# A change to a kernel

A Trainium2 kernel in raw Bass. Each change is traced through the code before it is run; then its result is given, and at the end why.

## The inputs

From the reference program:

~~~python
D_MODEL = 1024
BATCH = 1
SEQ = 128
DEPTH = 2
DEC_BATCH = 1
DEC_SEQ = 128
PAST_LEN = 128
GRID_W = 64
EPS = 1e-6
ROPE_BASE = 10000.0
QBLOCK = 128
H_A = 4
DH_A = 64
DV_A = 2 * DH_A
W_A = H_A * DV_A
C_B = 512
SHORT_K = 3
H_EMB = 33
H_FFN = 64
H_FAST_DECAY = 0.3
H_SLOW_DECAY = 1.5
H_TARGET = 1e-2
H_C = 4
DK_C = 64
DV_C = 128
W_C = H_C * DV_C
CHUNK = 128
N_EXPERTS = 16
N_GROUPS = 4
EXP_PER_GROUP = N_EXPERTS // N_GROUPS
TOP_K = 2
D_FF = 512
SPLIT_SIZES = (H_A * 2 * DH_A, H_A * 2 * DH_A, W_A, 3 * C_B, H_C * DK_C, H_C * DK_C, W_C, W_C)
D_IN = 2 * H_A * 2 * DH_A + W_A + 3 * C_B + 2 * H_C * DK_C + 2 * W_C
kernel_name = 'hybrid_diffattn_hyena_retnet_groupmoe_prefix'
~~~

The reference program's inputs, by name, type and shape:

~~~text
x_prompt: float32 [1, 128, 1024]
x_sample: float32 [1, 128, 1024]
cache_attn_k: float32 [1, 2, 128, 4, 128]
cache_attn_v: float32 [1, 2, 128, 4, 128]
state_retention: float32 [1, 2, 2, 4, 64, 128]
c: float32 [1, 1024]
c_ctx: float32 [1024]
w_ada: float32 [2, 1024, 6144]
b_ada: float32 [2, 6144]
norm1_g: float32 [2, 1024]
norm2_g: float32 [2, 1024]
final_g: float32 [1024]
w_in: float32 [2, 1024, 4608]
attn_lambda: float32 [2, 4, 64]
attn_subln_g: float32 [2, 128]
hy_conv_w: float32 [2, 3, 1536]
hy_conv_b: float32 [2, 1536]
hy_f_w1: float32 [2, 33, 64]
hy_f_b1: float32 [2, 64]
hy_f_w2: float32 [2, 64, 64]
hy_f_b2: float32 [2, 64]
hy_f_w3: float32 [2, 64, 1024]
hy_skip: float32 [2, 512]
ret_decay_exp: float32 [2, 2, 4]
w_branch_a: float32 [2, 512, 1024]
w_branch_b: float32 [2, 512, 1024]
w_branch_c: float32 [2, 512, 1024]
w_gate: float32 [2, 1024, 3072]
b_gate: float32 [2, 3072]
w_out: float32 [2, 1024, 1024]
w_router: float32 [1024, 16]
b_router: float32 [16]
moe_w1: float32 [2, 16, 1024, 512]
moe_w3: float32 [2, 16, 1024, 512]
moe_w2: float32 [2, 16, 512, 1024]
~~~

## The kernel

This version passes the check below. Parts that the changes do not touch are left out, as marked.

~~~python
import math
from contextlib import ExitStack
import numpy as np
import concourse.bass as bass
from concourse import mybir
F32 = mybir.dt.float32
ALU = mybir.AluOpType
ACT = mybir.ActivationFunctionType
AX = mybir.AxisListType
P = 128
D = 1024
DEPTH = 2
SEQ = 128
GROUPS = 2
TOK = GROUPS * SEQ
KT = D // P
EPS = 1e-6
GRID_W = 64
ROPE_BASE = 10000.0
H_A, DH_A, DV_A = 4, 64, 128
C_B = 512
SHORT_K = 3
H_EMB, H_FFN = 33, 64
# ... lines 24 to 29 stand in the diff
ROUND = 12582912.0
SIN_EDGE = 3.1415925
PIECE = 2048
SLOTS = 8
W_IN_ORDER = [1536 + 256 * i for i in range(6)] + [3072, 3328, 3584, 3840, 0, 256, 512, 768,
                                                   1024, 1280, 4096, 4352]
# ... lines 36 to 42 stand in the diff
    at, out = 0, {}
    for name, n in parts:
# ... lines 45 to 56 left out
SHD, N_SHD = columns(("final", 8), ("router", 128), ("b_router", 16), ("cond", 16))
def constant_columns():
# ... lines 59 to 72 left out
    row, col = (i // GRID_W).astype(np.float32), (i % GRID_W).astype(np.float32)
# ... lines 74 to 101 left out
    one = np.ones((P, 1))
# ... lines 103 to 105 left out
    put("df", np.maximum(d, 0))
    put("db", np.maximum(-d, 0))
    put("mf", d >= 0)
    put("mb", d <= 0)
# ... lines 110 to 121 stand in the diff
        s_probs_ready = sem("probs_ready")
        s_amixT_ready = sem("amixT_ready")
# ... lines 124 to 129 left out
        s_bank_free = [sem(f"bank_free{b}") for b in range(8)]
# ... lines 131 to 135 left out
        s_decay_exp = sem("decay_exp")
        s_decay_ln = sem("decay_ln")
# ... lines 138 to 151 stand in the diff
        s_hid = [sem(f"hid{n}") for n in range(3)]
        s_hid_arg = sem("hid_arg")
# ... lines 154 to 178 left out
        s_qa_copied = sem("qa_copied")
# ... lines 180 to 190 left out
        s_stored = sem("stored")
        s_stores_read = sem("stores_read")
# ... lines 193 to 199 left out
        s_vector_link = sem("vector_link")
        s_vr_copied = sem("vr_copied")
        s_weights_in = [sem(f"weights_in{slot}") for slot in range(SLOTS)]
        s_weights_used = sem("weights_used")
        s_x_in = sem("x_in")
# ... lines 205 to 216 left out
        def sb(name, *shape):
            return ctx.enter_context(nc.sbuf_tensor(name, list(shape), F32))
        ring = sb("ring", P, SLOTS, PIECE)
        cst = sb("cst", P, N_CST)
        shd = sb("shd", P, N_SHD)
        par = sb("par", P, N_PAR)
        x = sb("x", P, KT, TOK)
        h = sb("h", P, KT, TOK)
# ... lines 225 to 234 stand in the diff
        filt = sb("filt", P, 3, C_B)
        zt = sb("zt", P, C_B)
        ysp = sb("ysp", P, 2, C_B)
        tmp = sb("tmp", P, C_B)
# ... lines 239 to 249 left out
        ones = sb("ones", P, P)
        zeros = sb("zeros", P, P)
        modT = sb("modT", P, 48, 2)
        amp = sb("amp", P, 2, 8, 2)
        condT = sb("condT", P, 8, 32)
# ... lines 255 to 261 stand in the diff
            sm[:, 0:12], sm[:, 16:28], sm[:, 32:44], sm[:, 48:56], sm[:, 64:68], sm[:, 72:96],
            sm[:, 100:101], sm[:, 104:105])
# ... lines 264 to 267 left out
        arg = sm[:, 432:560]
        red = sm[:, 560:592]
# ... lines 270 to 278 stand in the diff
        def R(name, rows=P):
# ... lines 280 to 282 left out
        ident = C("ident")
# ... lines 284 to 287 left out
        def g_cols(g):
            return slice(g * SEQ, (g + 1) * SEQ)
# ... lines 290 to 305 stand in the diff
            pool.dma_start(shd[:, :], shared).then_inc(s_shared_in, 16)
            pool.memset(condT[:, :, :], 0.0).then_inc(s_cond_zero, 1)
            pool.memset(ones[:, :], 1.0).then_inc(s_ones_set, 1)
            pool.memset(zeros[:, :], 0.0).then_inc(s_zeros_set, 1)
            for layer in range(DEPTH):
                if layer:
                    pool.wait_ge(s_params_used, layer - 1 + 1)
                pool.dma_start(par[:, :], params[layer, :, :]).then_inc(s_params_in, 16)
                if layer == 0:
                    pool.dma_start(x[:, :, :], x_in).then_inc(s_x_in, 16)
                pool.dma_start(kc[:, :, :], k_cache[layer]).then_inc(s_cache_in, 16)
                pool.dma_start(vc[:, :], v_cache[layer]).then_inc(s_cache_in, 16)
                pool.dma_start(sc[:, :, :, :], s_cache[layer]).then_inc(s_cache_in, 16)
                pool.wait_ge(s_qa_copied, 4 * layer + 4)
                pool.dma_start(k_out[layer], qk[:, 4:8, 0:SEQ]).then_inc(s_stored, 16)
# ... lines 321 to 326 left out
                pool.sem_inc(s_stores_read, 1)
            pool.wait_ge(s_y_ready, 1)
            pool.dma_start(y_out, h[:, :, :]).then_inc(s_stored, 16)
            pool.wait_ge(s_stored, 16 * (4 * DEPTH + 1))
        @block.tensor
        def _(pe):
            held = [0] * 8
            pieces = [0]
            def take(b):
                if held[b]:
                    pe.wait_ge(s_bank_free[b], held[b])
                held[b] += 1
            def piece(width):
                n = pieces[0]
                pieces[0] += 1
                pe.wait_ge(s_weights_in[n % SLOTS], 16 * (n // SLOTS + 1))
                return ring[:, n % SLOTS, :].rearrange("p (k n) -> p k n", n=width)
            def then(bank_, event):
                pe.matmul(bank_[0:32, 510:512], zeros[:, 0:32], zeros[:, 0:2], start=False, stop=False,
                          skip_group_check=True).then_inc(event, 1)
            def ada(layer, q):
                w = [piece(256) for _ in range(4)]
                take(q % 2)
                for k in range(KT):
                    for j in range(4):
                        last = pe.matmul(bank[q % 2][32 * j:32 * j + 32, 0:256], condT[:, k, :],
                                         w[j][:, k, :], start=(k == 0), stop=(k == KT - 1),
                                         skip_group_check=True)
# ... lines 355 to 538 left out
            def merge(layer):
                u = U_MERGE
                for half in range(2):
                    for branch, src, event in ((1, uc, s_yb_ready), (2, gr, s_yc_ready),
# ... lines 543 to 557 left out
                        last.then_inc(s_weights_used, 1)
                        then(bank[b], s_proj_done)
            def out_proj(layer):
                for u in range(U_OUT, N_PROJ):
# ... lines 562 to 571 left out
                    last.then_inc(s_weights_used, 1)
                    then(bank[b], s_proj_done)
            def route(layer):
                take(5)
                for g in range(GROUPS):
                    for k in range(KT):
                        if g == 0:
                            pe.wait_ge(s_h_ready_v, KT * (2 * layer + 1) + k + 1)
                            pe.wait_ge(s_h_ready_s, KT * (2 * layer + 1) + k + 1)
                        last = pe.matmul(bank[5][:, g * 16:(g + 1) * 16], h[:, k, g_cols(g)],
# ... lines 582 to 628 stand in the diff
            for layer in range(DEPTH):
                for q in range(6):
# ... lines 631 to 680 left out
                        o_norm(layer, 3)
                merge(layer)
# ... lines 683 to 698 stand in the diff
            sc_e = act_e
            links = [0]
            def link(ins):
                links[0] += 1
                ins.then_inc(s_scalar_link, 1)
                sc_e.wait_ge(s_scalar_link, links[0])
            def squares(count, source, per):
                for half in range(2):
                    if source is s_x_in:
                        sc_e.wait_ge(s_x_in, 16)
                    else:
                        sc_e.wait_ge(source, per + 2 * half + 2)
                    sc_e.activation(h[:, 4 * half:4 * half + 4, :], x[:, 4 * half:4 * half + 4, :],
                                    ACT.Square).then_inc(s_x_squared, 1)
            def norm(count, which):
                sc_e.wait_ge(s_norm_mean, count + 1)
# ... lines 715 to 717 left out
                for k in range(KT):
                    sc_e.wait_ge(s_h_scaled, KT * count + k + 1)
                    sc_e.activation(h[:, k, 0:SEQ], h[:, k, 0:SEQ], ACT.Identity,
                                    scale=amp[:, which, k, 0:1],
                                    bias=modT[:, 24 * which + k, 0:1]).then_inc(s_h_ready_s, 1)
            def o_rms(layer, j):
# ... lines 724 to 728 left out
                sc_e.activation(tmp[:, :], rinv[:, :], ACT.Sqrt).then_inc(s_o_root, 1)
# ... lines 730 to 733 left out
            for layer in range(DEPTH):
                sc_e.wait_ge(s_consts_in, 16)
                sc_e.wait_ge(s_params_in, 16 * (layer + 1))
                sc_e.activation(lgs[:, :], par[:, PAR["rde"][0]:PAR["rde_q"][1]], ACT.Exp,
                                scale=-math.log(2.0)).then_inc(s_decay_exp, 1)
# ... lines 739 to 743 left out
                for t in range(2):
                    for way, name in enumerate(("xf", "xb")):
                        sc_e.activation(xi[:, t, way, :], C(name), ACT.Exp,
                                        scale=lgm[:, 8 + 2 * t + way:9 + 2 * t + way])
# ... lines 748 to 851 left out
                def state_copy():
                    for way in range(2):
# ... lines 854 to 857 left out
                        sc_e.sem_inc(s_bank_free[4 + way], 1)
# ... lines 859 to 868 left out
                for u in (16, 17):
                    _, src, _ = unit(u)
                    t = 2 * (u - U_GR)
                    sc_e.activation(gr[:, t:t + 2, :], src, ACT.Tanh, scale=0.5).then_inc(
# ... lines 873 to 887 left out
                squares(2 * layer + 1, s_x_mixed, 4 * layer)
# ... lines 889 to 900 stand in the diff
        def _(dve):
            links = [0]
            def link(ins):
                links[0] += 1
                ins.then_inc(s_vector_link, 1)
                dve.wait_ge(s_vector_link, links[0])
            def tt(out, a, b, op):
                return dve.tensor_tensor(out, a, b, op)
            def ts(out, a, s1, op0, s2=None, op1=None):
                if op1 is None:
                    return dve.tensor_scalar(out, a, s1, None, op0)
                return dve.tensor_scalar(out, a, s1, s2, op0, op1)
            def stt(out, a, s, b, op0, op1):
                return dve.scalar_tensor_tensor(out, a, s, b, op0, op1)
            def norm(count, which):
                dve.wait_ge(s_norm_sum, count + 1)
                link(ts(rmsi[:, :], bank[4][:, 0:TOK], 1.0 / D, ALU.mult, EPS, ALU.add))
                dve.sem_inc(s_bank_free[4], 1)
                dve.sem_inc(s_norm_mean, 1)
                dve.wait_ge(s_norm_root, count + 1)
                link(dve.reciprocal(rmsi[:, :], rms[:, :]))
                for k in range(KT):
                    tt(h[:, k, :], x[:, k, :], rmsi[:, :], ALU.mult).then_inc(s_h_scaled, 1)
                    dve.wait_ge(s_h_scaled, KT * count + k + 1)
                    if which is None:
                        link(ts(h[:, k, :], h[:, k, :], H("final")[:, k:k + 1], ALU.mult))
                    else:
                        ts(h[:, k, SEQ:TOK], h[:, k, SEQ:TOK], amp[:, which, k, 1:2], ALU.mult,
                           modT[:, 24 * which + k, 1:2], ALU.add).then_inc(s_h_ready_v, 1)
# ... lines 930 to 944 left out
            for layer in range(DEPTH):
# ... lines 946 to 1153 left out
                for u in range(U_OUT, N_PROJ):
                    src, free = unit(u)
# ... lines 1156 to 1168 left out
                e_, sel_, tmp_, oh1, oh2 = (rt[:, n, :, :] for n in range(5))
                link(dve.tensor_reduce(red[:, 0:2], lg3, AX.X, ALU.max))
                link(tt(e_, lg3, per_token(red[:, 0:2]), ALU.subtract))
                dve.sem_inc(s_bank_free[5], 1)
# ... lines 1173 to 1197 left out
                gm4 = red[:, 16:24].unsqueeze(2).broadcast_to([P, 8, 4])
                gb4 = red[:, 8:16].unsqueeze(2).broadcast_to([P, 8, 4])
                link(tt(s4, s4, gm4, ALU.mult))
                link(tt(s4, s4, gb4, ALU.add))
# ... lines 1202 to 1236 stand in the diff
                        t = 2 * b + c
                        for g in range(GROUPS):
                            link(stt(x[:, t, g_cols(g)], src[:, c, g_cols(g)],
                                     modT[:, 40 + t, g:g + 1], x[:, t, g_cols(g)], ALU.mult, ALU.add))
                    dve.sem_inc(s_bank_free[b], 1)
# ... lines 1242 to 1244 left out
def lay_out(a):
    def blocks(w, c0, width):
        k = w.shape[0] // P
        return w[:, c0:c0 + width].reshape(k, P, width).transpose(1, 0, 2).reshape(P, k * width)
    pieces = []
    for l in range(DEPTH):
        pieces += [blocks(a["w_ada"][l], c, 256) for c in range(0, 6 * D, 256)]
        pieces += [blocks(a["w_in"][l], c, 256) for c in W_IN_ORDER]
        pieces += [blocks(a["w_gate"][l], c, 256) for c in range(0, 3 * D, 256)]
# ... lines 1254 to 1268 stand in the diff
    for l in range(DEPTH):
        def put(name, v):
            params[l, :v.shape[0], PAR[name][0]:PAR[name][1]] = v
# ... lines 1272 to 1288 left out
    shared = np.zeros((P, N_SHD), np.float32)
# ... lines 1290 to 1294 left out
    x_in = x.T.reshape(KT, P, TOK).transpose(1, 0, 2)
    k_cache = a["cache_attn_k"][0].transpose(0, 3, 2, 1)
    v_cache = a["cache_attn_v"][0].reshape(DEPTH, SEQ, H_A * DV_A)
    s = a["state_retention"][0]
    s_cache = np.zeros((DEPTH, P, H_C, 2, DV_C), np.float32)
# ... lines 1300 to 1306 stand in the diff
         ("s_out", (DEPTH, 2, DK_C, H_C * DV_C))]
# ... lines 1308 to 1316 left out
    for name, shape in _OUTS:
        args.append(nc.dram_tensor(name, shape, F32, kind="ExternalOutput").ap())
# ... lines 1319 to 1325 left out
~~~

## The check

Each version is built for the chip and then run in the instruction-level simulator with its race detector on. The run must end, and the outputs must be finite and agree with the reference within bounds. A version can fail by a data race, a semaphore race, a deadlock, NaN or inf, wrong values, a read of memory that it has not written, or a refusal by the build. The simulator fills memory that was never written with NaN and refuses most reads of bytes that still belong to an earlier tile. The race detector takes semaphore waits and drains, with what follows from them, as order. Queue order serves between TensorE's matmuls and transposes, except in the row-tile case below; on another engine it does not order a compute instruction's write after an earlier compute instruction's read, whatever the distance. It also counts as data races, when nothing orders them, two engines on one PSUM bank and 32-partition quadrant, reads included; two matmuls from different row tiles of one tiling mode into one bank and quadrant; and two Pool instructions in which different Q7 cores both read or both write the same 16 partitions, the cores being counted from each operand's start partition. A wait on an engine's compute instruction covers its earlier compute instructions. Most reads of SBUF or PSUM bytes last written under another tensor's name are refused, padding included.

## Change 1, to the kernel above

~~~diff
--- before.py
+++ after.py
@@ -24,6 +24,10 @@
 H_C, DK_C, DV_C = 4, 64, 128
 N_EXPERTS, N_GROUPS, EPG = 16, 4, 4
 D_FF = 512
+PAIRS = N_EXPERTS // 2
+BLOCK = 64
+MORE = 2 * TOK // (BLOCK + 1)
+OVER = (TOK - 1) // BLOCK
 BIG = 1.0e30
 TWO_PI_HI = 6.28125
 TWO_PI_LO = 2.0 * math.pi - 6.28125
@@ -36,7 +40,8 @@
 U_HY, U_QR, U_KR, U_VR, U_QA, U_KA, U_VA, U_GR, U_GATE, U_MERGE, U_OUT = (
     0, 6, 7, 8, 10, 12, 14, 16, 18, 30, 42)
 N_PROJ = 46
-ADA_PIECES = 24
+DENSE_PIECES = 64
+PIECES = DENSE_PIECES + 6 * N_EXPERTS
 def lam_init(layer):
     return 0.8 - 0.6 * math.exp(-0.3 * layer)
 def columns(*parts):
@@ -110,12 +115,44 @@
     put("zf", (SEQ - 1 - i)[:, None])
     put("zb", i[:, None])
     return c.astype(np.float32)
-def trunk_program(nc, weights, params, consts, shared, x_in, k_cache, v_cache, s_cache,
+def trunk_program(nc, weights, experts, params, consts, shared, x_in, k_cache, v_cache, s_cache,
                   y_out, k_out, v_out, s_out):
     with ExitStack() as ctx:
         def sem(name):
             return ctx.enter_context(nc.semaphore(name))
         s_act_ready = sem("act_ready")
+        s_more_in = [sem(f"more_in{n}") for n in range(2)]
+        s_chosen = sem("chosen")
+        s_ranked = sem("ranked")
+        s_tokens_turned = sem("tokens_turned")
+        s_tokens_copied = sem("tokens_copied")
+        s_tokens_copied_s = sem("tokens_copied_s")
+        s_picks = sem("picks")
+        s_scat_sum = sem("scat_sum")
+        s_scat_ready = sem("scat_ready")
+        s_gathered = sem("gathered")
+        s_hgat_lo = sem("hgat_lo")
+        s_hgat_hi = sem("hgat_hi")
+        s_act_turned = sem("act_turned")
+        s_actT_ready = sem("actT_ready")
+        s_y_sum = sem("y_sum")
+        s_y_lo = sem("y_lo")
+        s_y_hi = sem("y_hi")
+        s_combined = sem("combined")
+        s_experts_done = sem("experts_done")
+        s_more_known = sem("more_known")
+        s_more_picked = sem("more_picked")
+        s_more_used = sem("more_used")
+        s_more_gathered = sem("more_gathered")
+        s_more_hgat = sem("more_hgat")
+        s_more_ff = sem("more_ff")
+        s_more_tanh = sem("more_tanh")
+        s_more_act = sem("more_act")
+        s_more_turned = sem("more_turned")
+        s_more_actT = sem("more_actT")
+        s_more_ysum = sem("more_ysum")
+        s_more_y = sem("more_y")
+        s_more_combined = sem("more_combined")
         s_mod_rows = sem("mod_rows")
         s_mod_rows_copied = sem("mod_rows_copied")
         s_cond_zero = sem("cond_zero")
@@ -138,14 +175,9 @@
         s_decay_log = sem("decay_log")
         s_decay_one = sem("decay_one")
         s_dft_done = sem("dft_done")
-        s_expert_done = sem("expert_done")
         s_ff_sum = sem("ff_sum")
         s_ff_tanh = sem("ff_tanh")
-        s_gate_ready = sem("gate_ready")
-        s_gate_wide = sem("gate_wide")
-        s_gates_turned = sem("gates_turned")
         s_gr_tanh = sem("gr_tanh")
-        s_gt_ready = sem("gt_ready")
         s_h_ready_s = sem("h_ready_s")
         s_h_ready_v = sem("h_ready_v")
         s_h_scaled = sem("h_scaled")
@@ -225,10 +257,11 @@
         gates = sb("gates", P, 24, TOK)
         uc = sb("uc", P, 12, TOK)
         qk = sb("qk", P, 8, TOK)
-        qkr = sb("qkr", P, 4, TOK)
+        mix = sb("mix", P, 8, TOK)
+        qkr = mix[:, 0:4, :]
         va = sb("va", P, GROUPS, 512)
         vr = sb("vr", P, GROUPS, 512)
-        gr = sb("gr", P, 4, TOK)
+        gr = mix[:, 4:8, :]
         kc = sb("kc", P, H_A, SEQ)
         vc = sb("vc", P, H_A * DV_A)
         sc = sb("sc", P, H_C, 2, DV_C)
@@ -255,7 +288,8 @@
         sm = sb("sm", P, 640)
         kz = probs[:, 0, :, :]
         sout = qkr[0:64, :, :].rearrange("p a b -> p (a b)").rearrange("p (a b) -> p a b", a=2)
-        gt = sb("gt", N_EXPERTS, TOK)
+        ints = ctx.enter_context(nc.sbuf_tensor("ints", [P, 2], mybir.dt.int32))
+        cnt = sb("cnt", P, 3, OVER * N_EXPERTS)
         rt = sb("rt", P, 6, 2, N_EXPERTS)
         pair = sb("pair", P, 8, 6)
         lgs, lgu, lgm, zeta, lamv, b_half, subg, neglam = (
@@ -270,9 +304,19 @@
         hs = uc[:, 0:4, :].rearrange("p a b -> p (a b)").rearrange("p (a b) -> p a b", a=2)
         habs = uc[:, 4:8, :].rearrange("p a b -> p (a b)").rearrange("p (a b) -> p a b", a=2)
         merged = uc[:, 4:12, :]
-        th = gates[:, 0:2, :]
-        sact = gates[:, 2:4, :]
-        act = gates[:, 4:12, :]
+        def flat(a):
+            return a.rearrange("p a b -> p (a b)")
+        htok = flat(gates[:, 0:8, :]).rearrange("p (g n) -> p g n", g=2)
+        hgat = flat(gates[:, 8:12, :]).rearrange("p (k s) -> p k s", k=KT)
+        th = flat(gates[:, 12:14, :])
+        act = flat(gates[:, 14:16, :])
+        actT = [flat(gates[:, 16 + 2 * i:18 + 2 * i, :]).rearrange("p (f s) -> p f s", f=4)
+                for i in range(2)]
+        scat = [gates[:, 20 + i, :] for i in range(3)]
+        ysb = flat(uc[:, 0:4, :])
+        pick = [uc[:, 4 + i, :].rearrange("p (g s) -> p g s", g=2) for i in range(2)]
+        pickg = [uc[:, 6 + i, :].rearrange("p (g s) -> p g s", g=2) for i in range(2)]
+        more = [flat(qk[:, :, :]), flat(mix[:, :, :])]
         bank = [ctx.enter_context(nc.psum_tensor(f"bank{b}", [P, 512], F32)) for b in range(8)]
         def C(name, rows=P):
             return cst[0:rows, CST[name][0]:CST[name][1]]
@@ -290,16 +334,27 @@
         block = ctx.enter_context(nc.Block())
         @block.sync
         def _(sp):
-            def load(slot, n):
-                sp.dma_start(ring[:, slot, :], weights[n, :, :]).then_inc(s_weights_in[slot], 16)
-            for slot in range(SLOTS):
-                load(slot, slot)
-            laps = weights.rearrange("(l s) p c -> l s p c", s=SLOTS)
-            with sp.Fori(1, laps.shape[0]) as lap:
-                for slot in range(SLOTS):
-                    sp.wait_ge(s_weights_used, lap * SLOTS + (slot + 1 - SLOTS))
-                    sp.dma_start(ring[:, slot, :], laps[bass.ds(lap, 1), slot, :, :].rearrange(
-                        "a p c -> (a p) c")).then_inc(s_weights_in[slot], 16)
+            laps = weights.rearrange("d (l s) p c -> d l s p c", s=SLOTS)
+            for layer in range(DEPTH):
+                base = layer * PIECES
+                if layer == 0:
+                    for slot in range(SLOTS):
+                        sp.dma_start(ring[:, slot, :], weights[0, slot, :, :]).then_inc(
+                            s_weights_in[slot], 16)
+                with sp.Fori(0 if layer else 1, laps.shape[1]) as lap:
+                    for slot in range(SLOTS):
+                        sp.wait_ge(s_weights_used, lap * SLOTS + (base + slot + 1 - SLOTS))
+                        sp.dma_start(ring[:, slot, :], laps[layer, bass.ds(lap, 1), slot, :, :].rearrange(
+                            "a p c -> (a p) c")).then_inc(s_weights_in[slot], 16)
+                n = base + DENSE_PIECES
+                for p in range(PAIRS + 1):
+                    todo = [(2 * p + c % 2, c // 2) for c in range(8)] if p < PAIRS else []
+                    todo += [(2 * p - 2 + c % 2, 4 + c // 2) for c in range(4)] if p else []
+                    for e, part in todo:
+                        sp.wait_ge(s_weights_used, n - SLOTS + 1)
+                        sp.dma_start(ring[:, n % SLOTS, :], experts[layer, e, part]).then_inc(
+                            s_weights_in[n % SLOTS], 16)
+                        n += 1
         @block.gpsimd
         def _(pool):
             pool.dma_start(cst[:, :], consts).then_inc(s_consts_in, 16)
@@ -582,47 +637,125 @@
                                          H("router")[:, k * 16:(k + 1) * 16], start=(k == 0),
                                          stop=(k == KT - 1))
                 last.then_inc(s_logits, 1)
-            def gates_turn(layer):
-                pe.wait_ge(s_gate_ready, layer + 1)
+            def ranks(layer):
+                pe.wait_ge(s_chosen, layer + 1)
                 take(5)
+                for col, parts in ((0, (("mf", 0),)), (1, (("mf", 1), (None, 0))),
+                                   (2, ((None, 0), (None, 1)))):
+                    for n, (m, g) in enumerate(parts):
+                        last = pe.matmul(bank[5][:, 16 * col:16 * col + 16],
+                                         C(m) if m else ones[:, :], rt[:, 3, g, :],
+                                         start=(n == 0), stop=(n == len(parts) - 1))
+                last.then_inc(s_ranked, 1)
+            def tokens_turn(layer):
+                for n in range(4):
+                    b = (4, 6, 7, 4)[n]
+                    take(b)
+                    for c in range(4):
+                        k = 4 * (n % 2) + c
+                        last = pe.transpose(bank[b][:, c * P:(c + 1) * P], h[:, k, g_cols(n // 2)],
+                                            ident)
+                    last.then_inc(s_tokens_turned, 1)
+            def gather(layer, p):
+                pe.wait_ge(s_picks, PAIRS * layer + p + 1)
+                take(4)
                 for g in range(GROUPS):
-                    last = pe.transpose(bank[5][0:16, g_cols(g)], rt[:, 5, g, :], ident)
-                last.then_inc(s_gates_turned, 1)
-            def moe_in(layer, e):
-                if e == 0:
-                    pe.wait_ge(s_gt_ready, layer + 1)
-                take(7)
-                pe.matmul(bank[7][:, 0:TOK], ident[0:N_EXPERTS, e:e + 1].broadcast_to([N_EXPERTS, P]), gt[:, :], start=True, stop=True).then_inc(
-                    s_gate_wide, 1)
+                    last = pe.transpose(bank[4][:, g_cols(g)], pickg[p % 2][:, g, :], ident)
+                last.then_inc(s_scat_sum, 1)
+                for half in (1, 0):
+                    take(4 + half)
+                    for c in range(4):
+                        k = 4 * half + c
+                        for g in range(GROUPS):
+                            if p == 0 and c == 0:
+                                pe.wait_ge(s_tokens_copied, 4 * (layer + 1))
+                            last = pe.matmul(bank[4 + half][:, c * P:(c + 1) * P],
+                                             htok[:, g, k * P:(k + 1) * P], pick[p % 2][:, g, :],
+                                             start=(g == 0), stop=(g == 1))
+                    last.then_inc(s_gathered, 1)
+            def moe_in(layer, p):
+                pe.wait_ge(s_hgat_lo, PAIRS * layer + p + 1)
+                pe.wait_ge(s_hgat_hi, PAIRS * layer + p + 1)
                 for half in range(2):
-                    w1, w3 = piece(256), piece(256)
-                    for c in range(2):
-                        n = 4 * e + 2 * half + c
-                        b = 4 + n % 3
-                        take(b)
-                        for j, w in enumerate((w1, w3)):
-                            for k in range(KT):
-                                last = pe.matmul(bank[b][:, j * TOK:(j + 1) * TOK],
-                                                 w[:, k, c * P:(c + 1) * P], h[:, k, :],
-                                                 start=(k == 0), stop=(k == KT - 1))
-                        if c == 0:
-                            last.then_inc(s_ff_sum, 1)
+                    for b in (6, 7):
+                        if half == 0:
+                            take(b)
+                        w = piece(256), piece(256)
+                        for k in range(KT):
+                            for j in range(2):
+                                last = pe.matmul(bank[b][64 * j:64 * j + 64, half * 256:half * 256 + 256],
+                                                 hgat[:, k, 64 * j:64 * j + 64], w[j][:, k, :],
+                                                 start=(k == 0), stop=(k == KT - 1),
+                                                 skip_group_check=True)
+                        last.then_inc(s_weights_used, 2)
+                then(bank[7], s_ff_sum)
+            def act_turn(layer, p):
+                pe.wait_ge(s_act_ready, PAIRS * layer + p + 1)
+                take(6)
+                for f in range(4):
+                    last = pe.transpose(bank[6][:, f * P:(f + 1) * P], act[:, f * P:(f + 1) * P], ident)
+                last.then_inc(s_act_turned, 1)
+            def moe_out(layer, p):
+                pe.wait_ge(s_actT_ready, PAIRS * layer + p + 1)
+                for half in range(2):
+                    w = piece(512), piece(512)
+                    take(4 + half)
+                    for f in range(4):
+                        for j in range(2):
+                            last = pe.matmul(bank[4 + half][64 * j:64 * j + 64, :],
+                                             actT[p % 2][:, f, 64 * j:64 * j + 64], w[j][:, f, :],
+                                             start=(f == 0), stop=(f == 3), skip_group_check=True)
                     last.then_inc(s_weights_used, 2)
-                    then(bank[b], s_ff_sum)
-            def moe_out(layer, e):
-                for half in range(2):
-                    w = piece(512)
-                    for d in range(4):
-                        dt = 4 * half + d
-                        for f in range(4):
-                            if half == 0 and d == 0:
-                                pe.wait_ge(s_act_ready, 64 * layer + 4 * e + f + 1)
-                            last = pe.matmul(bank[dt // 2][:, (dt % 2) * TOK:(dt % 2 + 1) * TOK],
-                                             w[:, f, d * P:(d + 1) * P],
-                                             act[:, 4 * (e % 2) + f, :], start=False, stop=False,
-                                             skip_group_check=True)
-                    last.then_inc(s_weights_used, 1)
-                then(bank[0], s_expert_done)
+                    then(bank[4 + half], s_y_sum)
+                combine(s_y_lo, s_y_hi, PAIRS * layer + p + 1, s_scat_ready, scat[p % 3])
+                then(bank[0], s_combined)
+            def combine(lo, hi, count, scat_event, matrix):
+                pe.wait_ge(scat_event, count)
+                for dt in range(KT):
+                    if dt == 0:
+                        pe.wait_ge(lo, count)
+                    if dt == 4:
+                        pe.wait_ge(hi, count)
+                    pe.matmul(bank[dt // 2][:, (dt % 2) * TOK:(dt % 2 + 1) * TOK],
+                              ysb[:, dt * P:(dt + 1) * P], matrix, start=False, stop=False,
+                              skip_group_check=True)
+            def more_block(layer, i):
+                n = MORE * layer + i
+                def loaded(part):
+                    pe.wait_ge(s_more_in[part % 2], 16 * (3 * n + part // 2 + 1))
+                    return more[part % 2]
+                pe.wait_ge(s_more_picked, n + 1)
+                for g in range(GROUPS):
+                    pe.transpose(bank[6][:, g_cols(g)], pickg[0][:, g, :], ident)
+                for k in range(KT):
+                    for g in range(GROUPS):
+                        pe.matmul(bank[4 + k // 4][:, (k % 4) * P:(k % 4 + 1) * P],
+                                  htok[:, g, k * P:(k + 1) * P], pick[0][:, g, :],
+                                  start=(g == 0), stop=(g == 1))
+                then(bank[5], s_more_gathered)
+                pe.wait_ge(s_more_hgat, n + 1)
+                for part in range(4):
+                    w = loaded(part).rearrange("p (k n) -> p k n", n=256)
+                    cols = slice(256 * (part // 2), 256 * (part // 2) + 256)
+                    for k in range(KT):
+                        last = pe.matmul(bank[6 + part % 2][:, cols], hgat[:, k, :], w[:, k, :],
+                                         start=(k == 0), stop=(k == KT - 1))
+                    last.then_inc(s_more_used, 1)
+                then(bank[7], s_more_ff)
+                pe.wait_ge(s_more_act, n + 1)
+                for f in range(4):
+                    last = pe.transpose(bank[4][:, f * P:(f + 1) * P], act[:, f * P:(f + 1) * P], ident)
+                last.then_inc(s_more_turned, 1)
+                pe.wait_ge(s_more_actT, n + 1)
+                for part in range(4, 6):
+                    w = loaded(part).rearrange("p (f n) -> p f n", n=512)
+                    for f in range(4):
+                        last = pe.matmul(bank[2 + part][:, :], actT[0][:, f, :], w[:, f, :],
+                                         start=(f == 0), stop=(f == 3))
+                    last.then_inc(s_more_used, 1)
+                then(bank[7], s_more_ysum)
+                combine(s_more_y, s_more_y, n + 1, s_more_y, scat[0])
+                then(bank[0], s_more_combined)
             pe.wait_ge(s_cond_ready, 1)
             pe.wait_ge(s_ones_set, 1)
             pe.wait_ge(s_zeros_set, 1)
@@ -683,16 +816,38 @@
                 out_proj(layer)
                 norm_sum(2 * layer + 1)
                 route(layer)
-                gates_turn(layer)
+                tokens_turn(layer)
+                ranks(layer)
                 for b in range(4):
                     take(b)
                     pe.matmul(bank[b][:, :], zeros[:, :], h[:, 0:2, :], start=True, stop=False,
                               skip_group_check=True)
-                for e in range(N_EXPERTS):
-                    moe_in(layer, e)
-                    if e:
-                        moe_out(layer, e - 1)
-                moe_out(layer, N_EXPERTS - 1)
+                gather(layer, 0)
+                for p in range(PAIRS):
+                    moe_in(layer, p)
+                    if p + 1 < PAIRS:
+                        gather(layer, p + 1)
+                    act_turn(layer, p)
+                    if p:
+                        moe_out(layer, p - 1)
+                moe_out(layer, PAIRS - 1)
+                for b in range(4, 8):
+                    take(b)
+                pe.wait_ge(s_more_known, layer + 1)
+                blocks = pe.value_load(ints[0:1, 0:1], min_val=0, max_val=MORE)
+                for i in range(MORE):
+                    with pe.If(blocks > i):
+                        more_block(layer, i)
+                    with pe.Else():
+                        for event in (s_more_gathered, s_more_ff, s_more_turned, s_more_ysum,
+                                      s_more_combined):
+                            if MORE * layer + i:
+                                pe.wait_ge(event, MORE * layer + i)
+                            pe.sem_inc(event, 1)
+                        if MORE * layer + i:
+                            pe.wait_ge(s_more_used, 6 * (MORE * layer + i))
+                        pe.sem_inc(s_more_used, 6)
+                then(bank[0], s_experts_done)
             norm_sum(2 * DEPTH)
         @block.scalar
         def _(act_e):
@@ -889,12 +1044,72 @@
                 norm(2 * layer + 1, 1)
                 sc_e.wait_ge(s_logits_shifted, layer + 1)
                 sc_e.activation(rt[:, 0, :, :], rt[:, 0, :, :], ACT.Exp).then_inc(s_logits_exp, 1)
-                for n in range(4 * N_EXPERTS):
-                    sc_e.wait_ge(s_ff_sum, 64 * layer + n + 1)
-                    if 64 * layer + n - 1 > 0:
-                        sc_e.wait_ge(s_act_ready, 64 * layer + n - 1)
-                    sc_e.activation(th[:, n % 2, :], bank[4 + n % 3][:, 0:TOK], ACT.Tanh,
-                                    scale=0.5).then_inc(s_ff_tanh, 1)
+                for n in (1, 3):
+                    sc_e.wait_ge(s_tokens_turned, 4 * layer + n + 1)
+                    b = (4, 6, 7, 4)[n]
+                    sc_e.activation(htok[:, n // 2, 512:1024], bank[b][:, :], ACT.Copy).then_inc(
+                        s_tokens_copied_s, 1)
+                    sc_e.wait_ge(s_tokens_copied_s, 2 * layer + (n + 1) // 2)
+                    sc_e.sem_inc(s_bank_free[b], 1)
+                    sc_e.sem_inc(s_tokens_copied, 1)
+                def gathered(p):
+                    n = PAIRS * layer + p
+                    sc_e.wait_ge(s_scat_sum, n + 1)
+                    sc_e.activation(scat[p % 3], bank[4][:, 0:TOK], ACT.Copy).then_inc(s_scat_ready, 1)
+                    sc_e.wait_ge(s_scat_ready, n + 1)
+                    sc_e.sem_inc(s_bank_free[4], 1)
+                    sc_e.wait_ge(s_gathered, 2 * n + 2)
+                    sc_e.activation(flat(hgat[:, 0:4, :]), bank[4][:, :], ACT.Copy).then_inc(
+                        s_hgat_lo, 1)
+                    sc_e.wait_ge(s_hgat_lo, n + 1)
+                    sc_e.sem_inc(s_bank_free[4], 1)
+                def out_low(p):
+                    n = PAIRS * layer + p
+                    sc_e.wait_ge(s_y_sum, 2 * n + 1)
+                    if n:
+                        sc_e.wait_ge(s_combined, n)
+                    sc_e.activation(ysb[:, 0:512], bank[4][:, :], ACT.Copy).then_inc(s_y_lo, 1)
+                    sc_e.wait_ge(s_y_lo, n + 1)
+                    sc_e.sem_inc(s_bank_free[4], 1)
+                gathered(0)
+                for p in range(PAIRS):
+                    n = PAIRS * layer + p
+                    sc_e.wait_ge(s_ff_sum, n + 1)
+                    sc_e.activation(th, bank[6][:, :], ACT.Tanh, scale=0.5).then_inc(s_ff_tanh, 1)
+                    if p + 1 < PAIRS:
+                        gathered(p + 1)
+                    sc_e.wait_ge(s_act_turned, n + 1)
+                    sc_e.activation(flat(actT[p % 2]), bank[6][:, :], ACT.Copy).then_inc(
+                        s_actT_ready, 1)
+                    sc_e.wait_ge(s_actT_ready, n + 1)
+                    sc_e.sem_inc(s_bank_free[6], 1)
+                    if p:
+                        out_low(p - 1)
+                out_low(PAIRS - 1)
+                sc_e.wait_ge(s_more_known, layer + 1)
+                blocks = sc_e.value_load(ints[0:1, 0:1], min_val=0, max_val=MORE)
+                for i in range(MORE):
+                    with sc_e.If(blocks > i):
+                        sc_e.wait_ge(s_more_picked, MORE * layer + i + 1)
+                        e = sc_e.value_load(ints[0:1, 1:2], min_val=0, max_val=N_EXPERTS - 1)
+                        for part in range(6):
+                            n = 6 * (MORE * layer + i) + part
+                            if n >= 2:
+                                sc_e.wait_ge(s_more_used, n - 1)
+                            sc_e.dma_start(more[part % 2], experts[layer, bass.ds(e, 1), part, :, :]
+                                           .rearrange("a p c -> (a p) c")).then_inc(
+                                               s_more_in[part % 2], 16)
+                        sc_e.wait_ge(s_more_ff, MORE * layer + i + 1)
+                        sc_e.activation(th, bank[6][:, :], ACT.Tanh, scale=0.5).then_inc(
+                            s_more_tanh, 1)
+                    with sc_e.Else():
+                        if MORE * layer + i:
+                            sc_e.wait_ge(s_more_tanh, MORE * layer + i)
+                        sc_e.sem_inc(s_more_tanh, 1)
+                        for part in range(2):
+                            if MORE * layer + i:
+                                sc_e.wait_ge(s_more_in[part], 48 * (MORE * layer + i))
+                            sc_e.sem_inc(s_more_in[part], 48)
             squares(2 * DEPTH, s_x_moe, 4 * (DEPTH - 1))
             norm(2 * DEPTH, None)
         @block.vector
@@ -1202,35 +1417,143 @@
                 first_max(oh1, sel_, N_EXPERTS, falling[:, 0:16])
                 link(stt(sel_, oh1, -4.0 * BIG, sel_, ALU.mult, ALU.add))
                 first_max(oh2, sel_, N_EXPERTS, falling[:, 0:16])
-                link(tt(oh1, oh1, oh2, ALU.add))
+                tt(oh1, oh1, oh2, ALU.add).then_inc(s_chosen, 1)
+                dve.wait_ge(s_chosen, layer + 1)
+                for n in (0, 2):
+                    dve.wait_ge(s_tokens_turned, 4 * layer + n + 1)
+                    b = (4, 6, 7, 4)[n]
+                    link(dve.tensor_copy(htok[:, n // 2, 0:512], bank[b][:, :]))
+                    dve.sem_inc(s_bank_free[b], 1)
+                    dve.sem_inc(s_tokens_copied, 1)
                 link(tt(tmp_, oh1, e_, ALU.mult))
                 link(dve.tensor_reduce(red[:, 2:4], tmp_, AX.X, ALU.add))
                 link(dve.reciprocal(red[:, 4:6], red[:, 2:4]))
                 link(tt(tmp_, tmp_, per_token(red[:, 4:6]), ALU.mult))
-                ts(rt[:, 5, :, :], tmp_, 0.5, ALU.mult).then_inc(s_gate_ready, 1)
-                dve.wait_ge(s_gates_turned, layer + 1)
-                link(dve.tensor_copy(gt[:, :], bank[5][0:16, 0:TOK]))
+                gate, rank = rt[:, 5, :, :], rt[:, 4, :, :]
+                link(ts(gate, tmp_, 0.5, ALU.mult))
+                dve.wait_ge(s_ranked, layer + 1)
+                link(tt(rank, bank[5][:, 0:32].rearrange("p (a b) -> p a b", a=2), oh1, ALU.mult))
+                count = cnt[:, 2, 0:N_EXPERTS]
+                link(dve.tensor_copy(count, bank[5][:, 32:48]))
                 dve.sem_inc(s_bank_free[5], 1)
-                dve.sem_inc(s_gt_ready, 1)
-                for e in range(N_EXPERTS):
-                    for f in range(4):
-                        n = 4 * e + f
-                        b = 4 + n % 3
-                        dve.wait_ge(s_ff_tanh, 64 * layer + n + 1)
-                        if N_EXPERTS * layer + e - 1 > 0:
-                            dve.wait_ge(s_expert_done, N_EXPERTS * layer + e - 1)
-                        link(stt(sact[:, n % 2, :], th[:, n % 2, :], 1.0, bank[b][:, 0:TOK], ALU.add,
-                                 ALU.mult))
-                        link(tt(sact[:, n % 2, :], sact[:, n % 2, :], bank[b][:, TOK:2 * TOK],
-                                ALU.mult))
-                        dve.sem_inc(s_bank_free[b], 1)
-                        if f == 0:
-                            dve.wait_ge(s_gate_wide, N_EXPERTS * layer + e + 1)
-                        link(tt(act[:, 4 * (e % 2) + f, :], sact[:, n % 2, :], bank[7][:, 0:TOK],
-                                ALU.mult))
-                        dve.sem_inc(s_act_ready, 1)
+                slots = C("xf")[:, 0:BLOCK]
+                def picks(p):
+                    n = PAIRS * layer + p
+                    if p >= 2:
+                        dve.wait_ge(s_gathered, 2 * (n - 1))
+                    for g in range(GROUPS):
+                        for j in range(2):
+                            e, c = 2 * p + j, slice(64 * j, 64 * j + 64)
+                            ts(pick[p % 2][:, g, c], slots, rank[:, g, e:e + 1], ALU.is_equal)
+                            last = ts(pickg[p % 2][:, g, c], slots, rank[:, g, e:e + 1], ALU.is_equal,
+                                      gate[:, g, e:e + 1], ALU.mult)
+                    last.then_inc(s_picks, 1)
+                    dve.wait_ge(s_picks, n + 1)
+                def gathered(p):
+                    n = PAIRS * layer + p
+                    dve.wait_ge(s_gathered, 2 * n + 1)
+                    dve.tensor_copy(flat(hgat[:, 4:8, :]), bank[5][:, :]).then_inc(s_hgat_hi, 1)
+                    dve.wait_ge(s_hgat_hi, n + 1)
+                    dve.sem_inc(s_bank_free[5], 1)
+                def out_high(p):
+                    n = PAIRS * layer + p
+                    dve.wait_ge(s_y_sum, 2 * n + 2)
+                    if n:
+                        dve.wait_ge(s_combined, n)
+                    dve.tensor_copy(ysb[:, 512:1024], bank[5][:, :]).then_inc(s_y_hi, 1)
+                    dve.wait_ge(s_y_hi, n + 1)
+                    dve.sem_inc(s_bank_free[5], 1)
+                picks(0)
+                flags, upto, other = (cnt[:, n, :] for n in range(3))
+                for c in (2, 1, 0):
+                    link(ts(flags[:, 16 * c:16 * c + 16], count, BLOCK * (c + 1.0), ALU.is_gt))
+                src, dst = flags, upto
+                step = 1
+                while step < OVER * N_EXPERTS:
+                    link(dve.tensor_copy(dst[:, 0:step], src[:, 0:step]))
+                    link(tt(dst[:, step:], src[:, step:], src[:, :OVER * N_EXPERTS - step], ALU.add))
+                    src, dst = dst, (other if dst is upto else upto)
+                    step *= 2
+                upto = src
+                dve.tensor_copy(ints[:, 0:1], upto[:, OVER * N_EXPERTS - 1:]).then_inc(s_more_known, 1)
+                gathered(0)
+                for p in range(PAIRS):
+                    n = PAIRS * layer + p
+                    if p + 1 < PAIRS:
+                        picks(p + 1)
+                    dve.wait_ge(s_ff_tanh, n + 1)
+                    if n:
+                        dve.wait_ge(s_act_turned, n)
+                    link(stt(act, th, 1.0, bank[6][:, :], ALU.add, ALU.mult))
+                    dve.sem_inc(s_bank_free[6], 1)
+                    tt(act, act, bank[7][:, :], ALU.mult).then_inc(s_act_ready, 1)
+                    dve.wait_ge(s_act_ready, n + 1)
                     dve.sem_inc(s_bank_free[7], 1)
-                dve.wait_ge(s_expert_done, N_EXPERTS * (layer + 1))
+                    if p + 1 < PAIRS:
+                        gathered(p + 1)
+                    if p:
+                        out_high(p - 1)
+                out_high(PAIRS - 1)
+                def more_block(i):
+                    n = MORE * layer + i
+                    if i:
+                        dve.wait_ge(s_more_combined, n)
+                    one = tmp[:, 0:48]
+                    link(stt(one, upto, i + 1.0, flags, ALU.is_equal, ALU.mult))
+                    byexp = tmp[:, 64:80]
+                    link(tt(byexp, one[:, 0:16], one[:, 16:32], ALU.add))
+                    link(tt(byexp, byexp, one[:, 32:48], ALU.add))
+                    link(tt(tmp[:, 96:112], byexp, C("xf")[:, 0:16], ALU.mult))
+                    link(dve.tensor_reduce(red[:, 0:1], tmp[:, 96:112], AX.X, ALU.add))
+                    link(ts(ints[:, 1:2], red[:, 0:1], -1.0, ALU.add))
+                    link(ts(tmp[:, 112:128], one[:, 16:32], 2.0, ALU.mult))
+                    link(tt(tmp[:, 112:128], tmp[:, 112:128], one[:, 0:16], ALU.add))
+                    link(stt(tmp[:, 112:128], one[:, 32:48], 3.0, tmp[:, 112:128], ALU.mult, ALU.add))
+                    link(dve.tensor_reduce(red[:, 1:2], tmp[:, 112:128], AX.X, ALU.add))
+                    link(ts(red[:, 1:2], red[:, 1:2], -float(BLOCK), ALU.mult))
+                    wide_ = tmp[:, 128:160].rearrange("p (a b) -> p a b", a=2)
+                    both = byexp.unsqueeze(1).broadcast_to([P, 2, 16])
+                    link(tt(wide_, rank, both, ALU.mult))
+                    link(dve.tensor_reduce(red[:, 2:4], wide_, AX.X, ALU.add))
+                    link(ts(red[:, 2:4], red[:, 2:4], red[:, 1:2], ALU.add))
+                    link(tt(wide_, gate, both, ALU.mult))
+                    link(dve.tensor_reduce(red[:, 4:6], wide_, AX.X, ALU.add))
+                    link(dve.memset(pick[0], 0.0))
+                    link(dve.memset(pickg[0], 0.0))
+                    for g in range(GROUPS):
+                        link(ts(pick[0][:, g, 0:64], slots, red[:, 2 + g:3 + g], ALU.is_equal))
+                        link(ts(pickg[0][:, g, 0:64], slots, red[:, 2 + g:3 + g], ALU.is_equal,
+                                red[:, 4 + g:5 + g], ALU.mult))
+                    dve.sem_inc(s_more_picked, 1)
+                    dve.wait_ge(s_more_gathered, n + 1)
+                    link(dve.tensor_copy(scat[0], bank[6][:, 0:TOK]))
+                    link(dve.tensor_copy(flat(hgat[:, 0:4, :]), bank[4][:, :]))
+                    link(dve.tensor_copy(flat(hgat[:, 4:8, :]), bank[5][:, :]))
+                    dve.sem_inc(s_more_hgat, 1)
+                    dve.wait_ge(s_more_tanh, n + 1)
+                    link(stt(act, th, 1.0, bank[6][:, :], ALU.add, ALU.mult))
+                    link(tt(act, act, bank[7][:, :], ALU.mult))
+                    dve.sem_inc(s_more_act, 1)
+                    dve.wait_ge(s_more_turned, n + 1)
+                    link(dve.tensor_copy(flat(actT[0]), bank[4][:, :]))
+                    dve.sem_inc(s_more_actT, 1)
+                    dve.wait_ge(s_more_ysum, n + 1)
+                    link(dve.tensor_copy(ysb[:, 0:512], bank[6][:, :]))
+                    link(dve.tensor_copy(ysb[:, 512:1024], bank[7][:, :]))
+                    dve.sem_inc(s_more_y, 1)
+                blocks = dve.value_load(ints[0:1, 0:1], min_val=0, max_val=MORE)
+                dve.wait_ge(s_combined, PAIRS * (layer + 1))
+                for i in range(MORE):
+                    before = links[0]
+                    with dve.If(blocks > i):
+                        more_block(i)
+                    with dve.Else():
+                        for event in (s_more_picked, s_more_hgat, s_more_act, s_more_actT, s_more_y):
+                            dve.sem_inc(event, 1)
+                        dve.sem_inc(s_vector_link, links[0] - before)
+                dve.wait_ge(s_experts_done, layer + 1)
+                for b in range(4, 8):
+                    dve.sem_inc(s_bank_free[b], 1)
                 for b in range(4):
                     src = tiles(b)
                     for c in range(2):
@@ -1254,15 +1577,12 @@
         for half in range(2):
             pieces += [blocks(a[n][l], 512 * half, 512) for n in ("w_branch_b", "w_branch_c", "w_branch_a")]
         pieces += [blocks(a["w_out"][l], c, 256) for c in range(0, D, 256)]
-        def second(e):
-            return [blocks(a["moe_w2"][l, e], c, 512) for c in (0, 512)]
-        for e in range(N_EXPERTS):
-            for c in (0, 256):
-                pieces += [blocks(a["moe_w1"][l, e], c, 256), blocks(a["moe_w3"][l, e], c, 256)]
-            if e:
-                pieces += second(e - 1)
-        pieces += second(N_EXPERTS - 1)
-    weights = np.stack(pieces)
+    weights = np.stack(pieces).reshape(DEPTH, DENSE_PIECES, P, PIECE)
+    experts = np.stack([np.stack([
+        np.stack([blocks(a["moe_w1"][l, e], 0, 256), blocks(a["moe_w3"][l, e], 0, 256),
+                  blocks(a["moe_w1"][l, e], 256, 256), blocks(a["moe_w3"][l, e], 256, 256),
+                  blocks(a["moe_w2"][l, e], 0, 512), blocks(a["moe_w2"][l, e], 512, 512)])
+        for e in range(N_EXPERTS)]) for l in range(DEPTH)])
     def rows(v):
         return v.reshape(-1, P).T
     params = np.zeros((DEPTH, P, N_PAR), np.float32)
@@ -1300,7 +1620,7 @@
     for hh in range(H_C):
         r = 64 * (hh % 2)
         s_cache[:, r:r + 64, hh] = s[:, :, hh].transpose(0, 2, 1, 3)
-    out = dict(weights=weights, params=params, consts=constant_columns(), shared=shared, x_in=x_in,
+    out = dict(weights=weights, experts=experts, params=params, consts=constant_columns(), shared=shared, x_in=x_in,
                k_cache=k_cache, v_cache=v_cache, s_cache=s_cache)
     return {n: np.ascontiguousarray(v) for n, v in out.items()}
 _OUTS = [("y_out", (P, KT, TOK)), ("k_out", (DEPTH, P, H_A, SEQ)), ("v_out", (DEPTH, SEQ, H_A * DV_A)),
~~~

### Trace

1. Hunks in order.
- Constants: PAIRS=8, BLOCK=64, MORE=512//65=7, OVER=255//64=3, DENSE_PIECES=64, PIECES=64+96=160.
- Signature and semaphores: `experts` added, about thirty semaphores added, five removed.
- Buffers: `mix` holds `qkr` and `gr`; `gt` gone; `ints` and `cnt` new; views over `gates`, `uc`, `qk`, `mix`.
- Sync: dense laps per layer, then expert pieces in pair order.
- Tensor: `ranks`, `tokens_turn`, `gather`, new `moe_in`, `act_turn`, `moe_out`, `combine`, `more_block`.
- Scalar: token copies, `gathered`, `out_low`, conditional loads.
- Vector: ranks, picks, prefix sum, activation, overflow blocks, bank frees.
- Host: `weights` as (2,64,P,PIECE), plus `experts`.

2. Ring. Dense pieces number 24+18+12+6+4=64, so 8 laps. Layer 1 has base 160, and 160%8=0, so slot 0 matches piece 160. Its first wait is 0+160+0+1-8=153, meaning piece 152 is used. Expert piece 64 waits for 57. Sync's order at p=0 is (0,part0),(1,part0),(0,part1),(1,part1) and so on; `moe_in` takes w1 for both experts, then w3 for both, then the second halves. At p=1 the tail is (0,4),(1,4),(0,5),(1,5), matching `moe_out(layer, 0)` after `moe_in(layer, 1)`. The last trip, p=8, loads only four. `then_inc(s_weights_used, 2)` sits on j=1's last matmul, issued after j=0's, and PE completes in order. Counts agree.

3. Space. `qkr` and `gr` at 4 KiB each become `mix` at 8 KiB. `gt` gives back 1024 bytes; `cnt` takes 576 and `ints` 8. Usage falls.

4. Token turning. Banks are 4,6,7,4. n=0 is copied and freed by Vector, n=1 by Scalar, n=2 by Vector, n=3 by Scalar. Does the second take of bank 4 block for ever? Vector signals `s_chosen` and then waits for turn 1; PE turns before `ranks`, so no cycle. The destination `htok` is gates 0:8, whose merge uses are Vector's reads; PE waits for `s_merged` in out_proj before it turns the tokens. PE reads it after `pe.wait_ge(s_tokens_copied, 4 * (layer + 1))`, which needs all four increments, so the two incrementing engines leave no ambiguity.

5. Ranks. `rt[:, 3]` is oh1, signalled by `s_chosen`. Columns 0:16 get group 0's ordering product, 16:32 get group 1's plus group 0's total, 32:48 the full count. The three groups run one after another in bank 5, so `first_mm` clearing earlier bits costs no data. The definition of d is left out, but either direction of "mf" includes the token itself and gives unique ranks 1..count. `rank` overwrites oh2 only after its use. Unselected tokens have rank 0; do slots start at 1? "xf" is filled in left-out lines. The new `ints` expression subtracts 1 from the xf-weighted expert index, consistent with xf=1,2,..., the retention exponent, but the value itself cannot be confirmed.

6. Picks and gather. `picks(2)` waits for `s_gathered` 2: gather 0 finished reading buffer 0. Each expert pair fills columns 0:64 and 64:128. Gather 0 takes bank 4 for the transposes, 5 for half 1, then 4 again after Scalar copies `scat`. The half-1 increment gives 2n+1, which Vector awaits for bank 5; 2n+2 lets Scalar copy bank 4. Can these overwrite `hgat` while `moe_in(p)` reads it? PE issues `gather(p+1)` after `moe_in(p)` and completes in order, so its increment covers those reads.

7. Expert matmuls. Outputs start at partitions 0 and 64, with M=64 and K=128: different column quadrants, one row tile. Each j's start clears only its own two quadrants. The second half's start in columns 256:512 clears bits after columns 0:256 are finished, keeping the data, as the Trainium skill (PSUM) states for first_mm. `then` adds zero where a matmul has already set the bits. Scalar reads bank 6 for `th`; Vector waits for `s_ff_tanh` before reading bank 6, so no bank collision.

8. Activation chain. Vector writes `act` after `s_act_turned` n. It frees 6 after its linked read, and 7 after `s_act_ready`. PE takes 6 for the turn, Scalar frees it. Scalar's tanh, `gathered(p+1)`, actT copy, `out_low(p-1)` follow PE's order moe_in, gather, act_turn, moe_out. Vector's picks, act, gathered, out_high do as well. A middle trip, p=3: moe_out(2) takes 4 and 5 after gather(4)'s copies free them; no cycle. At p=7 no gather runs; out_low(7) and out_high(7) release both banks.

9. Buffer reuse. `scat` has three slots: gather(p+1) rewrites the slot of p-2, combined in iteration p-1. `actT` has two: slot p was last read by moe_out(p-2), earlier than act_turn(p). `ysb` is guarded by `s_combined` n on both engines. Banks 0..3 are started over all 512 columns, so combine adds.

10. Prefix sum. Flags test count >64, >128, >192. Six doubling steps alternate cnt 1 and cnt 2, ending in cnt 2; `count` lies there but is no longer needed. The last value goes to `ints[:, 0:1]`. Vector loads it without waiting on `s_more_known`; is the write complete? Later waits on Vector's own `s_y_hi` cover it. PE and Scalar wait for `s_more_known`.

11. Branches not taken. PE waits for its old counts and adds 1 per event, 6 to `s_more_used`. Scalar adds 48 to each `s_more_in`, equal to three loads. Vector adds its five events and `links[0] - before`, so later absolute link waits remain right. In layer 1, n=7 expects 16*22, and 336+16=352 agrees.

12. Branches taken. Index i+1 selects one flag; the offset is 64, 128 or 192. Bank handoffs alternate under hgat, act and actT events. One doubt is `sc_e.dma_start(more[part % 2], ...)`: its first trip at n=0 has no `s_more_used` wait and writes `qk`, from which Pool stores `k_out`, and `mix`, from which `sout` is stored. Whether `s_stores_read` is awaited before that is in left-out lines. It needs an expert with over 64 of 256 tokens, against a mean of 32.

13. Final frees. PE takes 4..7, Vector frees them after `s_experts_done`; the output read of banks 0..3 follows the same event.

14. Weighing. The regular path closes on counts, banks and layouts. The riskiest access is the overflow load into `qk` and `mix`, reached only by strong imbalance and perhaps ordered by unseen waits. On the regular path the riskiest is `hgat` overwritten for the next pair, closed by `dve.wait_ge(s_gathered, 2 * n + 1)` and Scalar's `sc_e.wait_ge(s_gathered, 2 * n + 2)`. The forecast is a pass, with a data race in the overflow path as the main alternative.

Verdict before the run: it passes the check (chance of passing: 72 in 100).

### Result

The version failed with a data race.

~~~text
RaceCondition: Single-core race (core 0)
WRITE(qk) without proper synchronization with prior op READ(qk) that updates stored to 16, but this WRITE only waited on stored >= 0. Both are SDMA packets (numbered per (queue, engine) ring, over the whole run, in the order their producers registered them): prior is packets on SWDGE queue 0 (qPoolDynamic) engines 0,1,2,3,4,5,6,7,8,9,10,11,12,13,14,15 (#7 on engine 0); current is packets on HWDGE queue of Activation (qActDynamicHW) engines 0,1,2,3,4,5,6,7,8,9,10,11,12,13,14,15 (#0 on engine 0): different DMA queues, and nothing but a waited semaphore orders packets across queues. Remedy: wait  [cut]
Prior Instruction I-603 :  PL DMACopy wait:S[qa_copied]>=4 out=[dt.float32@k_out_set:[[128, 512], [1, 1], [1, 128]]] in=[dt.float32@qk_set+1024:[[2048, 128], [256, 4], [1, 128]]] queue=qPoolDynamic mode=Copy oob_is_err=True cce_op=AluOpType.bypass single_packet=False ant_dge_precooked=False  update:S[stored]+=16
Current Instruction I-7703 : ACT DMACopy out=[dt.float32@qk_set:[[2048, 128], [1, 2048]], R64[Activation_bcreg0_lo:Activation_bcreg0_hi]] in=[dt.float32@in_experts_set:R[Activation_tmp_7701][[2048, 128], [1, 2048]], R64[Activation_bcreg0_lo:Activation_bcreg0_hi]] queue=qActDynamicHW mode=Copy oob_is_err=True cce_op=AluOpType.bypass single_packet=False ant_dge_precooked=True  update:S[more_in0]+=16
~~~

## Trying a fix

Step 12 found it: Activation's first `sc_e.dma_start(more[part % 2], ...)` (I-7703, WRITE(qk), `stored` >= 0) races Pool's `k_out` store (I-603). Part 1 likewise overwrites `mix` under `sout`. Before either load, Activation needs all four stores' count. The message's remedy is cut.

~~~diff
--- before.py
+++ after.py
@@ -1088,4 +1088,5 @@
                 out_low(PAIRS - 1)
                 sc_e.wait_ge(s_more_known, layer + 1)
+                sc_e.wait_ge(s_stored, 16 * 4 * (layer + 1))
                 blocks = sc_e.value_load(ints[0:1, 0:1], min_val=0, max_val=MORE)
                 for i in range(MORE):
~~~

Pool's last wait, `16 * (4 * DEPTH + 1)`, gives four stores per layer plus `y_out`, so 64 and 128 cover every store from `qk` and `mix` before the loads. The stores' producers precede the expert phase, so no cycle appears; layer 1's stores need later projections, which orders their increments after the first wait. The main risk is a second fault further along the overflow blocks, which had barely begun when the race stopped the run. Chance of passing: 77 in 100.

The patched version passed the check.

The run confirms that a wait on `s_stored` closes the reported race; no run tested the `mix` load alone, and the patched version was not run on a chip. The patch cures the fault. Scalar now waits for all the layer's stores even when no extra block runs. Four stores per layer is inferred from Pool's final total, and the store of `sout` from `mix` stands in left-out lines.

## Why change 1 failed

The deciding rule is in the Trainium skill (DMA): DMAs on different queues are not ordered by their issue; a waited completion semaphore orders them. `s_more_known` and `s_more_picked` come from Vector and carry no order with Pool's stores.

A chip has the same missing order: a late read would put expert weights into `k_out`. The store is issued long before, so damage is probably rare; this was not run on a chip.

The old kernel streamed expert weights only through `ring`, so no printed line of its expert phase writes `qk`.

The trace in hindsight. Step 12 reached the right place: "its first trip at n=0 has no `s_more_used` wait and writes `qk`, from which Pool stores `k_out`". It then set the access aside as needing "an expert with over 64 of 256 tokens, against a mean of 32". The mean, 2·256/16 = 32, is right, but it sets no upper bound on the largest expert's count. The failing run shows that a block was taken. Step 14 leaned on the same assumption and on "perhaps ordered by unseen waits".

The printed code pointed the other way. The old expert phase never wrote `qk`, so it had no need of such a wait, and the new Scalar lines from `s_more_known` to the load contain none for `s_stored` or `s_stores_read`. The new user of the buffer had to bring its own wait, as the patched version does.

To carry over. When a change reuses a buffer as a DMA destination, list the earlier DMAs on other queues that read or write that buffer and find a wait, or a chain of waits through other engines, that leads from their completion to the new DMA's issue. Do not discount a data-dependent branch because the average input would skip it.
